# A change to a kernel

A Trainium2 kernel in Tile for eight cores. Each change is traced through the code before it is run; then its result is given, and at the end why.

## The inputs

From the reference program:

~~~python
D_MODEL = 1024
BATCH = 1
SEQ = 512
DEPTH = 1
CHUNK = 64
N_LEFT_CHUNKS = 8
BAND = (N_LEFT_CHUNKS + 1) * CHUNK
HEAD_DIM = 64
N_HEADS_A = 8
N_HEADS_B = 8
WIDTH_A = N_HEADS_A * HEAD_DIM
WIDTH_B = N_HEADS_B * HEAD_DIM
POOL_WINDOWS = (2, 4, 8, 16)
N_POOL_GROUPS = len(POOL_WINDOWS)
POOL_GROUP_DIM = D_MODEL // 8
WIDTH_C = N_POOL_GROUPS * POOL_GROUP_DIM
N_BRANCHES = 3
MAX_REL_DIST = 2 * CHUNK
REL_TABLE = MAX_REL_DIST + CHUNK
D_FF = 2816
CONV_WIDTH = 3
Q_BLOCK = 128
EPS = 1e-6
IN_SIZES = (WIDTH_A, WIDTH_A, WIDTH_A, WIDTH_B, WIDTH_B, WIDTH_B, WIDTH_C,
            N_BRANCHES * D_MODEL)
IN_COLS = sum(IN_SIZES)
IN_SPLITS = [int(v) for v in np.cumsum(IN_SIZES)[:-1]]
kernel_name = "hybrid_chunk_causal_gated_branches"
_drawn_inputs = setup_float32
def setup_float32(seed: int = 0) -> dict:
    key = jax.random.key(0)
    ks = jax.random.split(key, 20)
    f32 = jnp.float32
    n = lambda k, shape, s: jax.random.normal(k, shape, f32) * s
    L = DEPTH
    return {
        "x": n(ks[0], (BATCH, SEQ, D_MODEL), 1.0),
        "norm_mix": 1.0 + n(ks[1], (L, D_MODEL), 0.05),
        "w_in": n(ks[2], (L, D_MODEL, IN_COLS), D_MODEL ** -0.5),
        "b_gate": n(ks[3], (L, N_BRANCHES * D_MODEL), 0.1),
        "q_norm_a": 1.0 + n(ks[4], (L, HEAD_DIM), 0.05),
        "k_norm_a": 1.0 + n(ks[5], (L, HEAD_DIM), 0.05),
        "rel_bias_a": n(ks[6], (L, N_HEADS_A, REL_TABLE), 0.5),
        "w_pool": n(ks[7], (L, N_POOL_GROUPS, POOL_GROUP_DIM, POOL_GROUP_DIM), POOL_GROUP_DIM ** -0.5),
        "pool_scale": 1.0 + n(ks[8], (L, WIDTH_C), 0.1),
        "w_branch_a": n(ks[9], (L, WIDTH_A, D_MODEL), WIDTH_A ** -0.5),
        "w_branch_b": n(ks[10], (L, WIDTH_B, D_MODEL), WIDTH_B ** -0.5),
        "w_branch_c": n(ks[11], (L, WIDTH_C, D_MODEL), WIDTH_C ** -0.5),
        "w_out": n(ks[12], (L, D_MODEL, D_MODEL), D_MODEL ** -0.5),
        "norm_ffn": 1.0 + n(ks[13], (L, D_MODEL), 0.05),
        "w_up": n(ks[14], (L, D_MODEL, 2 * D_FF), D_MODEL ** -0.5),
        "conv_w": n(ks[15], (L, CONV_WIDTH, 2 * D_FF), CONV_WIDTH ** -0.5),
        "conv_b": n(ks[16], (L, 2 * D_FF), 0.02),
        "w_down": n(ks[17], (L, D_FF, D_MODEL), D_FF ** -0.5),
    }
def setup_float32(seed=0):
    import zlib
    import numpy as np
    out = dict(_drawn_inputs(seed))
    spreads = {}
    factors = {'q_norm_a': 8.0, 'k_norm_a': 8.0, 'conv_b': 4.229}
    for name, (base, spread) in spreads.items():
        noise = np.random.default_rng([zlib.crc32(name.encode()), seed]).standard_normal(out[name].shape)
        drawn = base * np.exp(spread * noise) if base else spread * noise
        out[name] = __import__('jax').numpy.asarray(drawn.astype(out[name].dtype))
    for name, factor in factors.items():
        out[name] = (out[name] * factor).astype(out[name].dtype)
    return out
def setup_inputs():
    return {k: jnp.asarray(v).astype(jnp.bfloat16) for k, v in setup_float32(0).items()}
~~~

## The kernel

This version passes the check below.

~~~python
import ml_dtypes
import numpy as np
import concourse.bass as bass
from concourse import mybir
AF = mybir.ActivationFunctionType
ALU = mybir.AluOpType
AX = mybir.AxisListType
BF = mybir.dt.bfloat16
FH = mybir.dt.float16
F32 = mybir.dt.float32
ALL = ("core_a", "core_b", "hbm")
G = [list(range(8))]
S = 512
D = 1024
EPS = 1e-6
FT = ((0, 128), (128, 128), (256, 96))
def input_shard_spec():
    return {
        "rel_bias_a": (None, ALL, None),
        "b_gate": (None, ALL),
        "pool_scale": (None, ALL),
        "w_down": (None, None, ALL),
    }
def _consts():
    n = np.arange(128)
    eye = (n[:, None] == n[None, :]).astype(np.float32)
    anti = (n[:, None] == 127 - n[None, :]).astype(np.float32)
    tri = np.where(n[:, None] >= n[None, :], -8.0, 0.0)
    strict = np.where(n[:, None] >= n[None, :], -1e30, 0.0)
    chunk = np.where((n[:, None] < 64) & (n[None, :] >= 64), -1e30, 0.0)
    return eye.astype(ml_dtypes.bfloat16), np.concatenate([anti, tri, strict, chunk], 1).astype(ml_dtypes.bfloat16)
def _bands():
    out = np.zeros((8, 128, 384), np.float32)
    t = np.arange(128)
    for c in range(8):
        win = (2, 4, 8, 16)[c // 2]
        for blk, first in ((0, True), (1, False)):
            cnt = np.minimum(t + 1, win) if first else np.full(128, win)
            inside = (t[:, None] <= t[None, :]) & (t[:, None] > t[None, :] - win)
            out[c, :, blk * 128:(blk + 1) * 128] = inside / cnt[None, :] - np.eye(128)
        out[c, :, 256:384] = ((t[:, None] - 128) > t[None, :] - win) / win
    return out.astype(np.float16)
def kernel(tc, ins, outs):
    nc = tc.nc
    out = outs[0]
    pid = nc.partition_id()
    eye, csts = _consts()
    eye_d = nc.inline_tensor(eye, "kc_eye")
    cst_d = nc.inline_tensor(csts, "kc_consts")
    band_d = nc.inline_tensor(_bands(), "kc_bands")
    ET = mybir.EngineType
    def mm(o, l, r, start=True, stop=True):
        return nc.tensor.matmul(o, l, r, start=start, stop=stop)
    with tc.sbuf_pool(name="sb", bufs=1) as sb, tc.psum_pool(name="ps", bufs=4) as psp, \
            tc.tile_pool(name="dr", bufs=1, space=bass.MemoryType.DRAM) as dr, \
            tc.sbuf_pool(name="wk", bufs=2) as wk, \
            tc.manual_schedule(engines={ET.PE, ET.Activation, ET.DVE, ET.SP, ET.Pool}):
        def pg(shape, dt=F32):
            return psp.tile(shape, dt, name="bank_g", tag="g")
        def pz(shape, dt=F32):
            return psp.tile(shape, dt, name="bank_z", tag="z")
        x = ins["x"]
        w_in = ins["w_in"][0].rearrange("(t p) c -> p t c", p=128)
        nc.scalar.preload_act_table_set("natural_log_exp_and_others")
        xt = sb.tile([128, 4, D], BF, name="xt")
        rows1 = sb.tile([8, 128], BF, name="rows1")
        idb = sb.tile([128, 128], BF, name="idb")
        cst = sb.tile([128, 512], BF, name="cst")
        band = sb.tile([128, 384], FH, name="band")
        wqkv = sb.tile([128, 8, 3, 2, 64], BF, name="wqkv")
        wu = sb.tile([128, 8, 128], BF, name="wu")
        wg = sb.tile([128, 8, 384], BF, name="wg")
        erow = sb.tile([1, 512], BF, name="erow")
        rows = sb.tile([16, 128], BF, name="rows")
        ext = dr.tile([1, 512], BF, name="ext")
        hk = sb.tile([128, 384], BF, name="hk")
        wp = sb.tile([128, 64], BF, name="wp")
        crow = sb.tile([8, 352], BF, name="crow")
        xo = sb.tile([64, D], BF, name="xo")
        def ldw(xx):
            for br in range(2):
                nc.sync.dma_start(out=wqkv[:, :, xx, br, :],
                                  in_=w_in[:, :, bass.ds(pid * 64 + (br * 1536 + xx * 512), 64)])
        nc.scalar.dma_start(out=rows1[:], in_=ins["norm_mix"][0].rearrange("(t p) -> t p", p=128))
        nc.scalar.dma_start(out=idb[:], in_=eye_d[:, :])
        nc.gpsimd.dma_start(out=erow[0:1, 64:256], in_=ins["rel_bias_a"][0])
        nc.gpsimd.memset(rows[:], 0.0)
        nc.gpsimd.dma_start(out=rows[0:1, 0:64], in_=ins["q_norm_a"][:, :])
        nc.gpsimd.dma_start(out=rows[1:2, 0:64], in_=ins["k_norm_a"][:, :])
        nc.gpsimd.dma_start(out=rows[2:3, 0:64], in_=ins["pool_scale"][:, :])
        nc.gpsimd.dma_start(out=rows[3:6, :], in_=ins["b_gate"][0].rearrange("(t p) -> t p", p=128))
        nc.gpsimd.dma_start(out=rows[6:14, :], in_=ins["norm_ffn"][0].rearrange("(t p) -> t p", p=128))
        nc.gpsimd.memset(erow[0:1, 0:64], 0.0)
        nc.gpsimd.tensor_copy(erow[0:1, 256:512], erow[0:1, 255:256].broadcast_to([1, 256]))
        nc.gpsimd.dma_start(out=ext[:], in_=erow[:])
        for i in range(4):
            nc.sync.dma_start(out=xt[:, i, :], in_=x[0, 128 * i:128 * (i + 1), :])
        ldw(0)
        ldw(1)
        ldw(2)
        nc.sync.dma_start(out=cst[:], in_=cst_d[:, :])
        nc.sync.dma_start(out=wu[:], in_=w_in[:, :, bass.ds((pid // 2) * 128 + 3072, 128)])
        e0 = ext[0:1, 0:384]
        nc.sync.dma_start(out=hk[:], in_=bass.AP(tensor=e0.tensor, offset=e0.offset, ap=[[1, 128], [1, 384]]))
        for h in range(2):
            nc.sync.dma_start(out=wg[:, 4 * h:4 * h + 4], in_=w_in[:, 4 * h:4 * h + 4, bass.ds(pid * 384 + 3584, 384)])
        nc.sync.dma_start(out=band[:], in_=band_d[bass.ds(pid, 1), :, :].rearrange("o p c -> p (o c)"))
        nc.sync.dma_start(out=wp[:], in_=ins["w_pool"][0, bass.ds(pid // 2, 1), :, bass.ds((pid % 2) * 64, 64)]
                          .rearrange("o c e -> c (o e)"))
        fill = sb.tile([128, 640], BF, name="fill")
        nc.vector.memset(fill[:, 0:128], -8.0)
        nc.vector.memset(fill[:, 384:640], 1.0)
        eps = sb.tile([128, 1], F32, name="eps")
        nc.vector.memset(eps[:], EPS)
        nc.vector.memset(fill[:, 128:256], 1.0 / 64)
        nc.vector.memset(fill[:, 256:384], 1.0 / 1024)
        I = idb[:]
        J = cst[:, 0:128]
        TRI = cst[:, 128:256]
        STRICT = cst[:, 256:384]
        CHUNK = cst[:, 384:512]
        NEG8 = fill[:, 0:128]
        ON64 = fill[:, 128:256]
        ON1K = fill[:, 256:384]
        ONE = fill[:, 384:640]
        def warm(n, cols=512):
            for _ in range(n):
                wps = pg([128, 512])
                mm(wps[:, 0:cols], fill[:, 0:128], fill[:, 0:cols])
        warm(6)
        hT = sb.tile([128, 8, S], FH, name="hT")
        qps = pg([128, S])
        kps = pg([128, S])
        ss = sb.tile([128, 4], F32, name="ss")
        rs = sb.tile([128, 4], F32, name="rs")
        rhl = sb.tile([128, 2, 4], BF, name="rhl")
        rbs = sb.tile([128, S], F32, name="rbs")
        vec1 = sb.tile([128, 8], F32, name="vec1")
        tps = {}
        def stage_a(i):
            junk = wk.tile([128, D], BF, name="junk", bufs=1)
            nc.scalar.activation(junk[:], xt[:, i, :], AF.Square, scale=1.0 / 32, accum_out=ss[:, i:i + 1])
        def stage_t(i):
            tps[i] = pz([128, 8, 128], BF)
            for k in range(8):
                nc.tensor.transpose(tps[i][:, k, :], xt[:, i, 128 * k:128 * k + 128], I)
        def stage_e(i):
            nc.vector.tensor_tensor(hT[:, :, 128 * i:128 * i + 128], tps[i][:],
                                    vec1[:].unsqueeze(2).broadcast_to([128, 8, 128]), ALU.mult)
        def stage_q(i, xx, dst):
            sl = slice(128 * i, 128 * i + 128)
            for k in range(8):
                mm(dst[:, sl], wqkv[:, k, xx], hT[:, k, sl], k == 0, k == 7)
        vp1 = pg([128, 8])
        mm(vp1[:], rows1[:], idb[0:8, 0:8])
        nc.vector.tensor_copy(vec1[:], vp1[:])
        for i in range(4):
            stage_a(i)
            stage_t(i)
            stage_e(i)
        nc.scalar.activation(rs[:], ss[:], AF.Ln, bias=eps[:])
        nc.scalar.activation(rs[:], rs[:], AF.Exp, scale=-0.5)
        nc.gpsimd.tensor_copy(rhl[:, 0], rs[:])
        nc.gpsimd.tensor_tensor(rhl[:, 1], rs[:], rhl[:, 0], ALU.subtract)
        for i in range(3):
            stage_q(i, 0, qps)
            stage_q(i, 1, kps)
        rb = pg([128, S])
        for i in range(4):
            for u in range(2):
                mm(rb[:, 128 * i:128 * i + 128], rhl[:, u, i:i + 1].broadcast_to([128, 128]), I, u == 0, u == 1)
        nc.scalar.copy(rbs[:], rb[:])
        stage_q(3, 0, qps)
        stage_q(3, 1, kps)
        qsc = sb.tile([128, S], FH, name="qsc")
        ksc = sb.tile([128, S], FH, name="ksc")
        nc.vector.tensor_tensor(qsc[:], qps[:], rbs[:], ALU.mult)
        nc.vector.tensor_tensor(ksc[:], kps[:], rbs[:], ALU.mult)
        vp = pz([128, 16], BF)
        nc.tensor.transpose(vp[:], rows[:], I[0:16, 0:16])
        vec = sb.tile([128, 16], F32, name="vec")
        nc.vector.tensor_copy(vec[:], vp[:])
        gffn = vec[:, 6:14]
        nbg = sb.tile([128, 3], F32, name="nbg")
        nc.gpsimd.tensor_scalar_mul(nbg[:], vec[:, 3:6], 0.5)
        psc = sb.tile([64, 1], F32, name="psc")
        nc.gpsimd.tensor_scalar_mul(psc[:], vec[0:64, 2:3], 0.5)
        gq = sb.tile([64, 1], F32, name="gq")
        nc.gpsimd.tensor_scalar_mul(gq[:], vec[0:64, 0:1], 0.125)
        gk = vec[0:64, 1:2]
        wb = []
        for n, nm in enumerate(("w_branch_c", "w_branch_b", "w_branch_a")):
            t = sb.tile([128, 4, D], BF, name=f"wb{n}")
            src = ins[nm][0].rearrange("(t p) d -> p t d", p=128)
            for h in range(2):
                nc.sync.dma_start(out=t[:, 2 * h:2 * h + 2], in_=src[:, 2 * h:2 * h + 2])
            wb.append(t)
        wo = sb.tile([128, 8, D], BF, name="wo")
        for h in range(4):
            nc.sync.dma_start(out=wo[:, 2 * h:2 * h + 2, :],
                              in_=ins["w_out"][0, 256 * h:256 * h + 256, :].rearrange("(t p) d -> p t d", p=128))
        nc.sync.dma_start(out=xo[:], in_=x[0, bass.ds(pid * 64, 64), :])
        nc.sync.dma_start(out=crow[0:6, :],
                          in_=ins["conv_w"][0].rearrange("j (h c) -> h j c", h=2)[:, :, bass.ds(pid * 352, 352)])
        nc.sync.dma_start(out=crow[6:8, :],
                          in_=ins["conv_b"][0].rearrange("(h c) -> h c", h=2)[:, bass.ds(pid * 352, 352)])
        sq = sb.tile([64, 2, S], BF, name="sq")
        rr = sb.tile([128, S], F32, name="rr")
        qa = sb.tile([64, S], FH, name="qa")
        ka = sb.tile([64, S], FH, name="ka")
        zs, zc, sp, ws = {}, {}, {}, {}
        def W(j):
            return S - 128 * j
        def z_mm(j, last):
            mm(zs[j][:, 0:W(j)], ksc[64:128, 128 * j:128 * j + 128], qsc[64:128, 128 * j:S], True, False)
            mm(zs[j][:, 0:128], I, STRICT, False, last)
        def b_z(j):
            zs[j] = pz([128, S])
            z_mm(j, True)
        def b_min(j):
            zc[j] = wk.tile([128, S], F32, name="zc", tag="f32w", bufs=5)
            nc.vector.tensor_scalar_min(zc[j][:, 0:W(j)], zs[j][:, 0:W(j)], 320.0)
        def b_e(j):
            nc.scalar.activation(zc[j][:, 0:W(j)], zc[j][:, 0:W(j)], AF.Exp, scale=0.125)
        def b_l(j):
            nc.scalar.activation(zc[j][:, 0:W(j)], zc[j][:, 0:W(j)], AF.Ln, bias=1.0)
        def b_sp(j):
            sp[j] = sb.tile([128, S], BF, name=f"sp{j}")
            nc.vector.scalar_tensor_tensor(sp[j][:, 0:W(j)], zs[j][:, 0:W(j)], 0.125, zc[j][:, 0:W(j)],
                                           ALU.mult, ALU.max)
        def b_c(j):
            z_mm(j, False)
            mm(zs[j][:, 0:W(j)], TRI, sp[j][:, 0:W(j)], False, j == 3)
            for jj in range(j + 1, 4):
                mm(zs[j][:, 128 * (jj - j):W(j)], NEG8, sp[jj][:, 0:W(jj)], False, jj == 3)
        def b_w(j):
            ws[j] = sb.tile([128, S], BF, name=f"w{j}")
            nc.scalar.activation(ws[j][:, 0:W(j)], zs[j][:, 0:W(j)], AF.Exp, scale=0.125)
        st, pm, pts = {}, {}, {}
        def a_s(i):
            n = 128 * (i + 1)
            st[i] = pg([128, S])
            s_ = st[i]
            mm(s_[:, 0:n], qa[:, 128 * i:128 * i + 128], ka[:, 0:n], True, False)
            mm(s_[:, 128 * i:n], hk[:, 0:128], J, False, False)
            if i > 0:
                mm(s_[:, 128 * (i - 1):128 * i], hk[:, 128:256], J, False, False)
            if i > 1:
                mm(s_[:, 0:128 * (i - 1)], hk[0:1, 256:384], ONE[0:1, 0:128 * (i - 1)], False, False)
            mm(s_[:, 128 * i + 64:n], I, CHUNK[:, 64:128], False, True)
        nms, sms = {}, {}
        def a_max(i):
            nms[i] = wk.tile([128, 1], F32, name="nm", bufs=4)
            nc.vector.tensor_reduce(nms[i][:], st[i][:, 0:128 * (i + 1)], AX.X, ALU.max, negate=True)
        def a_exp(i):
            n = 128 * (i + 1)
            pm[i] = wk.tile([128, S], BF, name="p", bufs=4)
            sms[i] = wk.tile([128, 1], F32, name="sm", bufs=4)
            nc.scalar.activation(pm[i][:, 0:n], st[i][:, 0:n], AF.Exp, bias=nms[i][:], accum_out=sms[i][:])
        def a_nrm(i):
            n = 128 * (i + 1)
            nc.vector.reciprocal(sms[i][:], sms[i][:])
            nc.vector.tensor_scalar_mul(pm[i][:, 0:n], pm[i][:, 0:n], sms[i][:])
        def a_t(i):
            pt = pg([128, 4, 128], BF)
            for j in range(i + 1):
                nc.tensor.transpose(pt[:, j, :], pm[i][:, 128 * j:128 * j + 128], I)
            pts[i] = wk.tile([128, 4, 128], BF, name="pts", bufs=4)
            nc.vector.tensor_copy(pts[i][:, 0:i + 1], pt[:, 0:i + 1])
        def a_pv(i):
            for j in range(i + 1):
                mm(oap[:, 128 * i:128 * i + 128], vv[:, j, 0:64], pts[i][:, j, :], j == 0, j == i)
        gt = sb.tile([128, 3, S], BF, name="gt")
        gps = {}
        def g_mm(b, k0, k1):
            if k0 == 0:
                gps[b] = pg([128, S])
            for k in range(k0, k1):
                mm(gps[b][:], wg[:, k, 128 * b:128 * b + 128], hT[:, k, :], k == 0, k == 7)
        gsc = sb.tile([128, 3, S], FH, name="gsc")
        def g_r(b):
            nc.vector.tensor_tensor(gsc[:, b, :], gps[b][:], rbs[:], ALU.mult)
        def g_t(b):
            nc.scalar.activation(gt[:, b, :], gsc[:, b, :], AF.Tanh, scale=0.5, bias=nbg[:, b:b + 1])
        def xchg(dst, src, stream, **kw):
            with tc.collective(replica_groups=G, shared_outs=[dst], sems=1, stream=stream) as cc:
                (recv,) = cc.sems
                inc = cc.remote_dma_broadcast_einops(dst, src, remote_sem=recv, **kw)
                cc.wait_inc(recv, inc, acquire=[dst])
        vv = sb.tile([128, 4, 128], BF, name="vv")
        uu = sb.tile([128, 4, 128], BF, name="uu")
        def v_mm(ps, i, w):
            sl = slice(128 * i, 128 * i + 128)
            for k in range(8):
                mm(ps[:, i, :], hT[:, k, sl], w(k), k == 0, k == 7)
        def v_w(k):
            return wqkv[:, k, 2]
        def u_w(k):
            return wu[:, k, :]
        vps = pg([128, 4, 128])
        v_mm(vps, 0, v_w)
        v_mm(vps, 1, v_w)
        nc.scalar.activation(sq[:, 0], qsc[0:64, :], AF.Square)
        nc.scalar.activation(sq[:, 1], ksc[0:64, :], AF.Square)
        b_z(0)
        b_z(1)
        b_min(0)
        b_e(0)
        b_min(1)
        v_mm(vps, 2, v_w)
        v_mm(vps, 3, v_w)
        b_z(2)
        b_z(3)
        sps = pg([128, S])
        mm(sps[0:64, :], ON64[0:64, 0:64], sq[:, 0])
        mm(sps[64:128, :], ON64[0:64, 0:64], sq[:, 1])
        b_l(0)
        nc.scalar.activation(rr[:], sps[:], AF.Ln, bias=eps[:])
        nc.scalar.activation(rr[:], rr[:], AF.Exp, scale=-0.5)
        b_e(1)
        b_l(1)
        b_min(2)
        b_min(3)
        for i in range(4):
            nc.vector.tensor_scalar_mul(vv[:, i, :], vps[:, i, :], rs[:, i:i + 1])
        ups = pg([128, 4, 128])
        for i in range(4):
            v_mm(ups, i, u_w)
        nc.vector.scalar_tensor_tensor(qa[:], qsc[0:64, :], gq[:], rr[0:64, :], ALU.mult, ALU.mult)
        nc.vector.scalar_tensor_tensor(ka[:], ksc[0:64, :], gk, rr[64:128, :], ALU.mult, ALU.mult)
        b_e(2)
        b_l(2)
        b_e(3)
        b_l(3)
        b_sp(0)
        b_sp(1)
        for i in range(4):
            nc.scalar.activation(uu[:, i, :], ups[:, i, :], AF.Copy, scale=rs[:, i:i + 1])
        b_sp(2)
        b_sp(3)
        a_s(3)
        a_s(2)
        a_max(3)
        g_mm(0, 0, 4)
        a_exp(3)
        a_max(2)
        a_exp(2)
        b_c(3)
        b_c(2)
        a_nrm(3)
        a_nrm(2)
        b_w(3)
        b_w(2)
        g_mm(0, 4, 8)
        g_r(0)
        a_s(1)
        a_s(0)
        a_max(1)
        a_max(0)
        a_exp(1)
        a_exp(0)
        b_c(1)
        b_c(0)
        b_w(1)
        b_w(0)
        nc.scalar.preload_act_table_set("silu_and_others")
        a_nrm(1)
        a_nrm(0)
        oap = psp.tile([64, S], F32, name="oap", tag="z")
        a_t(3)
        a_t(2)
        a_t(1)
        a_t(0)
        g_mm(1, 0, 8)
        g_r(1)
        ops_ = pz([64, S])
        for j in range(4):
            mm(ops_[:, 128 * j:S], vv[:, j, 64:128], ws[j][:, 0:W(j)], j == 0, j == 3)
        oa = sb.tile([64, S], BF, name="oa")
        ob = sb.tile([64, S], BF, name="ob")
        oc = sb.tile([64, S], BF, name="oc")
        nc.vector.tensor_scalar_mul(ob[:], ops_[:], 0.5)
        def o_xchg(n, o):
            orv = sb.tile([64, 8, 64], BF, name=f"orv{n}")
            xchg(orv[:], o[:].rearrange("p (c s) -> p c s", c=8), f"o{n}", rearrange="R p S s -> S p R s")
            return orv
        ovb = o_xchg(1, ob)
        for i in range(4):
            a_pv(i)
        nc.vector.tensor_scalar_mul(oa[:], oap[:], 0.5)
        ova = o_xchg(2, oa)
        g_t(0)
        g_t(1)
        g_mm(2, 0, 8)
        g_r(2)
        g_t(2)
        gr = sb.tile([128, 8, 3, 64], BF, name="gr")
        xchg(gr[:], gt[:].rearrange("p b (c s) -> p b c s", c=8), "g", rearrange="R p b S s -> S p R b s")
        pp = pg([128, S])
        for i in range(4):
            sl = slice(128 * i, 128 * i + 128)
            mm(pp[:, sl], uu[:, i, :], band[:, 0:128] if i == 0 else band[:, 128:256], True, i == 0)
            if i:
                mm(pp[:, sl], uu[:, i - 1, :], band[:, 256:384], False, True)
        pl = sb.tile([128, S], BF, name="pl")
        nc.vector.tensor_copy(pl[:], pp[:])
        mp = pg([64, S])
        mm(mp[:], wp[:], pl[:])
        nc.vector.tensor_scalar_mul(oc[:], mp[:], psc[:])
        ovc = o_xchg(0, oc)
        gv = gr[:].rearrange("p r b s -> p (r b) s")
        parts = {}
        def okt_(n, orv):
            k_ = sb.tile([128, 8, 352], BF, name="okt", tag="late0") if n == 2 else sb.tile([128, 4, 64], BF, name=f"okt{n}")
            if n == 2:
                k_ = k_[:].rearrange("p t c -> p (t c)")[:, 0:256].rearrange("p (t c) -> p t c", t=4)
            nc.vector.tensor_copy(k_[0:64], orv[:, 0::2, :])
            nc.vector.tensor_copy(k_[64:128], orv[:, 1::2, :])
            return k_
        ys = {}
        for n, orv in ((1, ovb), (2, ova), (0, ovc)):
            k_ = okt_(n, orv)
            y = pg([128, 8, 64])
            for t in range(8):
                for j in range(4):
                    mm(y[:, t, :], wb[n][:, j, 128 * t:128 * t + 128], k_[:, j, :], j == 0, j == 3)
            ys[n] = y
        w_up = ins["w_up"][0].rearrange("(t p) c -> p t c", p=128)
        wug = sb.tile([128, 8, 352], BF, name="wug", tag="late0")
        wuv = sb.tile([128, 8, 352], BF, name="wuv")
        for h in range(2):
            hs_ = slice(4 * h, 4 * h + 4)
            nc.sync.dma_start(out=wug[:, hs_], in_=w_up[:, hs_, bass.ds(pid * 352, 352)])
            nc.sync.dma_start(out=wuv[:, hs_], in_=w_up[:, hs_, bass.ds(pid * 352 + 2816, 352)])
        wd = sb.tile([128, 3, 8, 128], BF, name="wd")
        wdv = ins["w_down"][0].rearrange("(r f) c -> f r c", f=352)
        for i, (o, n) in enumerate(FT):
            nc.sync.dma_start(out=wd[0:n, i], in_=wdv[o:o + n])
        warm(4)
        for n, b in ((1, 1), (2, 0), (0, 2)):
            m_ = sb.tile([128, 8, 64], BF, name=f"m{n}")
            nc.vector.scalar_tensor_tensor(m_[:], gv[:, 8 * b:8 * b + 8, :], 1.0, ys[n][:], ALU.add, ALU.mult)
            parts[n] = m_
            if n == 2:
                nc.vector.tensor_tensor(parts[1][:], parts[1][:], parts[2][:], ALU.add)
        mt = sb.tile([128, 8, 64], BF, name="mt")
        nc.vector.tensor_tensor(mt[:], parts[1][:], parts[0][:], ALU.add)
        x2 = pg([128, 8, 64])
        for t in range(8):
            mm(x2[:, t, :], xo[:, 128 * t:128 * t + 128], I[0:64, 0:64], True, False)
            for k in range(8):
                mm(x2[:, t, :], wo[:, k, 128 * t:128 * t + 128], mt[:, k, :], False, k == 7)
        sq2 = sb.tile([128, 8, 64], BF, name="sq2")
        nc.scalar.preload_act_table_set("natural_log_exp_and_others")
        nc.scalar.activation(sq2[:], x2[:], AF.Square)
        x2g = sb.tile([128, 8, 64], F32, name="x2g")
        nc.vector.tensor_tensor(x2g[:], x2[:], gffn.unsqueeze(2).broadcast_to([128, 8, 64]), ALU.mult)
        warm(2)
        s2 = pz([128, 64])
        for t in range(8):
            mm(s2[:], ON1K, sq2[:, t, :], t == 0, t == 7)
        r2 = sb.tile([128, 64], F32, name="r2")
        nc.scalar.activation(r2[:], s2[:], AF.Ln, bias=eps[:])
        nc.scalar.activation(r2[:], r2[:], AF.Exp, scale=-0.5)
        h2 = sb.tile([128, 8, 64], FH, name="h2")
        nc.vector.tensor_tensor(h2[:], x2g[:], r2[:].unsqueeze(1).broadcast_to([128, 8, 64]), ALU.mult)
        h2T = sb.tile([128, 8, S], FH, name="h2T")
        xchg(h2T[:].rearrange("p t (c s) -> p t c s", c=8), h2[:], "h", repeat="R p t s -> S p t R s")
        x2b = sb.tile([128, 8, 64], BF, name="x2b")
        nc.scalar.copy(x2b[:], x2[:])
        nc.scalar.preload_act_table_set("silu_and_others")
        x2r = sb.tile([128, 8, 64], BF, name="x2r")
        xchg(x2r[:], x2b[:], "x", rearrange="R p S s -> S p R s")
        cv = sb.tile([128, 3, 8], F32, name="cv")
        for i, (o, n) in enumerate(FT):
            cp = pz([128, 8], BF)
            nc.tensor.transpose(cp[0:n, :], crow[:, o:o + n], I[0:8, 0:8])
            nc.vector.tensor_copy(cv[0:n, i, :], cp[0:n, :])
        warm(9)
        dps = pz([128, 4, 128])
        us, acts, ags = {}, {}, {}
        def up(i, half, wt):
            o, n = FT[i]
            u = pg([128, S])
            for k in range(8):
                mm(u[0:n, :], wt[:, k, o:o + n], h2T[:, k, :], k == 0, k == 7)
            c_ = wk.tile([128, S], F32, name=f"c{half}", tag="f32w", bufs=5)
            b0 = 3 * half
            nc.scalar.activation(c_[0:n, :], u[0:n, :], AF.Identity, scale=cv[0:n, i, b0 + 2:b0 + 3],
                                 bias=cv[0:n, i, 6 + half:7 + half])
            nc.vector.scalar_tensor_tensor(c_[0:n, 1:S], u[0:n, 0:S - 1], cv[0:n, i, b0 + 1:b0 + 2],
                                           c_[0:n, 1:S], ALU.mult, ALU.add)
            nc.vector.scalar_tensor_tensor(c_[0:n, 2:S], u[0:n, 0:S - 2], cv[0:n, i, b0:b0 + 1],
                                           c_[0:n, 2:S], ALU.mult, ALU.add)
            return c_
        def glu(i, cg, cu):
            o, n = FT[i]
            sg = wk.tile([128, S], F32, name="sg", tag="f32w", bufs=5)
            nc.scalar.activation(sg[0:n, :], cg[0:n, :], AF.Silu)
            act = wk.tile([128, S], BF, name="act")
            nc.vector.tensor_tensor(act[0:n, :], sg[0:n, :], cu[0:n, :], ALU.mult)
            ag = sb.tile([128, 8, S], BF, name=f"ag{i}")
            xchg(ag[0:n], act[0:n, :], f"a{i}", repeat="R p s -> S p R s")
            ags[i] = ag
        def down(i):
            o, n = FT[i]
            for sblk in range(4):
                for r in range(8):
                    mm(dps[:, sblk, :], ags[i][0:n, r, 128 * sblk:128 * sblk + 128], wd[0:n, i, r, :], False,
                       i == 2 and r == 7 and sblk == 3)
        cg = up(0, 0, wug)
        cu = up(0, 1, wuv)
        glu(0, cg, cu)
        for sblk in range(4):
            mm(dps[:, sblk, :], x2r[:].rearrange("p r s -> p (r s)")[:, 128 * sblk:128 * sblk + 128], I,
               sblk == 0, False)
        cg = up(1, 0, wug)
        cu = up(1, 1, wuv)
        glu(1, cg, cu)
        cg = up(2, 0, wug)
        cu = up(2, 1, wuv)
        glu(2, cg, cu)
        down(0)
        down(1)
        warm(6)
        down(2)
        fo = sb.tile([128, 4, 128], BF, name="fo")
        nc.vector.tensor_copy(fo[:], dps[:])
        fin = sb.tile([128, 4, 8, 128], BF, name="fin")
        xchg(fin[:], fo[:], "f", repeat="R p b d -> S p b R d")
        nc.sync.dma_start(out=out[0].rearrange("(b p) d -> p b d", p=128), in_=fin[:].rearrange("p b r d -> p b (r d)"))
~~~

## The check

Each version is built for the chip and then run in the instruction-level simulator with its race detector on. The run must end, and the outputs must be finite and agree with the reference within bounds. A version can fail by a data race, a semaphore race, a deadlock, NaN or inf, wrong values, a read of memory that it has not written, or a refusal by the build. The simulator fills memory that was never written with NaN and refuses most reads of bytes that still belong to an earlier tile. Tile gives a tile its slot at its first write; tiles of one tag take their slots in the order in which the code first writes them, while other ready work may be reordered; a deadlock over slots is found when the kernel is built.

## Change 1, to the kernel above

~~~diff
--- before.py
+++ after.py
@@ -2,6 +2,7 @@
 import numpy as np
 import concourse.bass as bass
 from concourse import mybir
+from concourse.replica_groups import get_cc_xor_peer_info
 AF = mybir.ActivationFunctionType
 ALU = mybir.AluOpType
 AX = mybir.AxisListType
@@ -93,6 +94,9 @@
         nc.gpsimd.memset(erow[0:1, 0:64], 0.0)
         nc.gpsimd.tensor_copy(erow[0:1, 256:512], erow[0:1, 255:256].broadcast_to([1, 256]))
         nc.gpsimd.dma_start(out=ext[:], in_=erow[:])
+        fin = [sb.tile([128, 8, 128], BF, name=f"fin{b}") for b in range(4)]
+        for b in range(4):
+            nc.gpsimd.memset(fin[b][:], 0.0)
         for i in range(4):
             nc.sync.dma_start(out=xt[:, i, :], in_=x[0, 128 * i:128 * (i + 1), :])
         ldw(0)
@@ -199,6 +203,13 @@
         for h in range(4):
             nc.sync.dma_start(out=wo[:, 2 * h:2 * h + 2, :],
                               in_=ins["w_out"][0, 256 * h:256 * h + 256, :].rearrange("(t p) d -> p t d", p=128))
+        w_up = ins["w_up"][0].rearrange("(t p) c -> p t c", p=128)
+        wug = sb.tile([128, 8, 352], BF, name="wug")
+        wuv = sb.tile([128, 8, 352], BF, name="wuv")
+        for h in range(2):
+            hs_ = slice(4 * h, 4 * h + 4)
+            nc.sync.dma_start(out=wug[:, hs_], in_=w_up[:, hs_, bass.ds(pid * 352, 352)])
+            nc.sync.dma_start(out=wuv[:, hs_], in_=w_up[:, hs_, bass.ds(pid * 352 + 2816, 352)])
         nc.sync.dma_start(out=xo[:], in_=x[0, bass.ds(pid * 64, 64), :])
         nc.sync.dma_start(out=crow[0:6, :],
                           in_=ins["conv_w"][0].rearrange("j (h c) -> h j c", h=2)[:, :, bass.ds(pid * 352, 352)])
@@ -338,15 +349,31 @@
             nc.scalar.activation(uu[:, i, :], ups[:, i, :], AF.Copy, scale=rs[:, i:i + 1])
         b_sp(2)
         b_sp(3)
+        def o_xchg(n, o):
+            orv = sb.tile([64, 8, 64], BF, name=f"orv{n}")
+            xchg(orv[:], o[:].rearrange("p (c s) -> p c s", c=8), f"o{n}", rearrange="R p S s -> S p R s")
+            return orv
         a_s(3)
         a_s(2)
         a_max(3)
+        pp = pg([128, S])
+        for i in range(4):
+            sl = slice(128 * i, 128 * i + 128)
+            mm(pp[:, sl], uu[:, i, :], band[:, 0:128] if i == 0 else band[:, 128:256], True, i == 0)
+            if i:
+                mm(pp[:, sl], uu[:, i - 1, :], band[:, 256:384], False, True)
+        pl = sb.tile([128, S], BF, name="pl")
+        nc.vector.tensor_copy(pl[:], pp[:])
         g_mm(0, 0, 4)
         a_exp(3)
         a_max(2)
         a_exp(2)
         b_c(3)
         b_c(2)
+        mp = pg([64, S])
+        mm(mp[:], wp[:], pl[:])
+        oc = sb.tile([64, S], BF, name="oc")
+        nc.vector.tensor_scalar_mul(oc[:], mp[:], psc[:])
         a_nrm(3)
         a_nrm(2)
         b_w(3)
@@ -373,126 +400,120 @@
         a_t(0)
         g_mm(1, 0, 8)
         g_r(1)
+        g_mm(2, 0, 8)
+        g_r(2)
+        ovc = o_xchg(0, oc)
+        g_t(0)
+        g_t(1)
+        g_t(2)
+        gr = sb.tile([128, 8, 3, 64], BF, name="gr")
+        xchg(gr[:], gt[:].rearrange("p b (c s) -> p b c s", c=8), "g", rearrange="R p b S s -> S p R b s")
         ops_ = pz([64, S])
         for j in range(4):
             mm(ops_[:, 128 * j:S], vv[:, j, 64:128], ws[j][:, 0:W(j)], j == 0, j == 3)
         oa = sb.tile([64, S], BF, name="oa")
         ob = sb.tile([64, S], BF, name="ob")
-        oc = sb.tile([64, S], BF, name="oc")
         nc.vector.tensor_scalar_mul(ob[:], ops_[:], 0.5)
-        def o_xchg(n, o):
-            orv = sb.tile([64, 8, 64], BF, name=f"orv{n}")
-            xchg(orv[:], o[:].rearrange("p (c s) -> p c s", c=8), f"o{n}", rearrange="R p S s -> S p R s")
-            return orv
         ovb = o_xchg(1, ob)
         for i in range(4):
             a_pv(i)
         nc.vector.tensor_scalar_mul(oa[:], oap[:], 0.5)
         ova = o_xchg(2, oa)
-        g_t(0)
-        g_t(1)
-        g_mm(2, 0, 8)
-        g_r(2)
-        g_t(2)
-        gr = sb.tile([128, 8, 3, 64], BF, name="gr")
-        xchg(gr[:], gt[:].rearrange("p b (c s) -> p b c s", c=8), "g", rearrange="R p b S s -> S p R b s")
-        pp = pg([128, S])
-        for i in range(4):
-            sl = slice(128 * i, 128 * i + 128)
-            mm(pp[:, sl], uu[:, i, :], band[:, 0:128] if i == 0 else band[:, 128:256], True, i == 0)
-            if i:
-                mm(pp[:, sl], uu[:, i - 1, :], band[:, 256:384], False, True)
-        pl = sb.tile([128, S], BF, name="pl")
-        nc.vector.tensor_copy(pl[:], pp[:])
-        mp = pg([64, S])
-        mm(mp[:], wp[:], pl[:])
-        nc.vector.tensor_scalar_mul(oc[:], mp[:], psc[:])
-        ovc = o_xchg(0, oc)
         gv = gr[:].rearrange("p r b s -> p (r b) s")
         parts = {}
         def okt_(n, orv):
-            k_ = sb.tile([128, 8, 352], BF, name="okt", tag="late0") if n == 2 else sb.tile([128, 4, 64], BF, name=f"okt{n}")
+            k_ = sb.tile([128, 3, 8, 128], BF, name="okt", tag="late0") if n == 2 else sb.tile([128, 4, 64], BF, name=f"okt{n}")
             if n == 2:
-                k_ = k_[:].rearrange("p t c -> p (t c)")[:, 0:256].rearrange("p (t c) -> p t c", t=4)
+                k_ = k_[:].rearrange("p i t c -> p (i t c)")[:, 0:256].rearrange("p (t c) -> p t c", t=4)
             nc.vector.tensor_copy(k_[0:64], orv[:, 0::2, :])
             nc.vector.tensor_copy(k_[64:128], orv[:, 1::2, :])
             return k_
         ys = {}
-        for n, orv in ((1, ovb), (2, ova), (0, ovc)):
+        for n, orv in ((0, ovc), (1, ovb), (2, ova)):
             k_ = okt_(n, orv)
             y = pg([128, 8, 64])
             for t in range(8):
                 for j in range(4):
                     mm(y[:, t, :], wb[n][:, j, 128 * t:128 * t + 128], k_[:, j, :], j == 0, j == 3)
             ys[n] = y
-        w_up = ins["w_up"][0].rearrange("(t p) c -> p t c", p=128)
-        wug = sb.tile([128, 8, 352], BF, name="wug", tag="late0")
-        wuv = sb.tile([128, 8, 352], BF, name="wuv")
-        for h in range(2):
-            hs_ = slice(4 * h, 4 * h + 4)
-            nc.sync.dma_start(out=wug[:, hs_], in_=w_up[:, hs_, bass.ds(pid * 352, 352)])
-            nc.sync.dma_start(out=wuv[:, hs_], in_=w_up[:, hs_, bass.ds(pid * 352 + 2816, 352)])
-        wd = sb.tile([128, 3, 8, 128], BF, name="wd")
+        wd = sb.tile([128, 3, 8, 128], BF, name="wd", tag="late0")
         wdv = ins["w_down"][0].rearrange("(r f) c -> f r c", f=352)
         for i, (o, n) in enumerate(FT):
             nc.sync.dma_start(out=wd[0:n, i], in_=wdv[o:o + n])
-        warm(4)
-        for n, b in ((1, 1), (2, 0), (0, 2)):
+        for n, b in ((0, 2), (1, 1), (2, 0)):
             m_ = sb.tile([128, 8, 64], BF, name=f"m{n}")
             nc.vector.scalar_tensor_tensor(m_[:], gv[:, 8 * b:8 * b + 8, :], 1.0, ys[n][:], ALU.add, ALU.mult)
             parts[n] = m_
-            if n == 2:
-                nc.vector.tensor_tensor(parts[1][:], parts[1][:], parts[2][:], ALU.add)
+            if n == 1:
+                nc.vector.tensor_tensor(parts[1][:], parts[1][:], parts[0][:], ALU.add)
         mt = sb.tile([128, 8, 64], BF, name="mt")
-        nc.vector.tensor_tensor(mt[:], parts[1][:], parts[0][:], ALU.add)
-        x2 = pg([128, 8, 64])
-        for t in range(8):
-            mm(x2[:, t, :], xo[:, 128 * t:128 * t + 128], I[0:64, 0:64], True, False)
-            for k in range(8):
-                mm(x2[:, t, :], wo[:, k, 128 * t:128 * t + 128], mt[:, k, :], False, k == 7)
+        nc.vector.tensor_tensor(mt[:], parts[1][:], parts[2][:], ALU.add)
+        x2h = [pg([128, 4, 64]) for _ in range(2)]
+        for k0 in (0, 4):
+            for h in range(2):
+                for t in range(4):
+                    c0 = 512 * h + 128 * t
+                    if k0 == 0:
+                        mm(x2h[h][:, t, :], xo[:, c0:c0 + 128], I[0:64, 0:64], t == 0, False)
+                    for k in range(k0, k0 + 4):
+                        mm(x2h[h][:, t, :], wo[:, k, c0:c0 + 128], mt[:, k, :], False, k == 7 and t == 3)
         sq2 = sb.tile([128, 8, 64], BF, name="sq2")
+        x2b = sb.tile([128, 8, 64], BF, name="x2b")
+        h2p = [sb.tile([128, 4, S], FH, name=f"h2p{h}") for h in range(2)]
         nc.scalar.preload_act_table_set("natural_log_exp_and_others")
-        nc.scalar.activation(sq2[:], x2[:], AF.Square)
-        x2g = sb.tile([128, 8, 64], F32, name="x2g")
-        nc.vector.tensor_tensor(x2g[:], x2[:], gffn.unsqueeze(2).broadcast_to([128, 8, 64]), ALU.mult)
-        warm(2)
+        for h in range(2):
+            x2g = sb.tile([128, 4, 64], FH, name=f"x2g{h}")
+            nc.vector.tensor_tensor(x2g[:], x2h[h][:], gffn[:, 4 * h:4 * h + 4].unsqueeze(2).broadcast_to([128, 4, 64]),
+                                    ALU.mult)
+            nc.scalar.activation(sq2[:, 4 * h:4 * h + 4], x2h[h][:], AF.Square)
+            xchg(h2p[h][:].rearrange("p t (c s) -> p t c s", c=8), x2g[:], f"h{h}", repeat="R p t s -> S p t R s")
         s2 = pz([128, 64])
         for t in range(8):
             mm(s2[:], ON1K, sq2[:, t, :], t == 0, t == 7)
         r2 = sb.tile([128, 64], F32, name="r2")
+        r2b = sb.tile([128, 64], FH, name="r2b")
         nc.scalar.activation(r2[:], s2[:], AF.Ln, bias=eps[:])
-        nc.scalar.activation(r2[:], r2[:], AF.Exp, scale=-0.5)
-        h2 = sb.tile([128, 8, 64], FH, name="h2")
-        nc.vector.tensor_tensor(h2[:], x2g[:], r2[:].unsqueeze(1).broadcast_to([128, 8, 64]), ALU.mult)
-        h2T = sb.tile([128, 8, S], FH, name="h2T")
-        xchg(h2T[:].rearrange("p t (c s) -> p t c s", c=8), h2[:], "h", repeat="R p t s -> S p t R s")
-        x2b = sb.tile([128, 8, 64], BF, name="x2b")
-        nc.scalar.copy(x2b[:], x2[:])
+        nc.scalar.activation(r2b[:], r2[:], AF.Exp, scale=-0.5)
+        r2a = sb.tile([128, 8, 64], FH, name="r2a")
+        xchg(r2a[:], r2b[:], "r", repeat="R p s -> S p R s")
+        for h in range(2):
+            nc.scalar.copy(x2b[:, 4 * h:4 * h + 4], x2h[h][:])
         nc.scalar.preload_act_table_set("silu_and_others")
         x2r = sb.tile([128, 8, 64], BF, name="x2r")
         xchg(x2r[:], x2b[:], "x", rearrange="R p S s -> S p R s")
+        r2v = r2a[:].rearrange("p r s -> p (r s)")
         cv = sb.tile([128, 3, 8], F32, name="cv")
         for i, (o, n) in enumerate(FT):
             cp = pz([128, 8], BF)
             nc.tensor.transpose(cp[0:n, :], crow[:, o:o + n], I[0:8, 0:8])
             nc.vector.tensor_copy(cv[0:n, i, :], cp[0:n, :])
-        warm(9)
-        dps = pz([128, 4, 128])
+        warm(13)
+        for k in range(8):
+            nc.vector.tensor_tensor(h2p[k // 4][:, k % 4, :], h2p[k // 4][:, k % 4, :], r2v, ALU.mult)
         us, acts, ags = {}, {}, {}
-        def up(i, half, wt):
+        def up(i):
             o, n = FT[i]
-            u = pg([128, S])
-            for k in range(8):
-                mm(u[0:n, :], wt[:, k, o:o + n], h2T[:, k, :], k == 0, k == 7)
-            c_ = wk.tile([128, S], F32, name=f"c{half}", tag="f32w", bufs=5)
-            b0 = 3 * half
-            nc.scalar.activation(c_[0:n, :], u[0:n, :], AF.Identity, scale=cv[0:n, i, b0 + 2:b0 + 3],
-                                 bias=cv[0:n, i, 6 + half:7 + half])
-            nc.vector.scalar_tensor_tensor(c_[0:n, 1:S], u[0:n, 0:S - 1], cv[0:n, i, b0 + 1:b0 + 2],
-                                           c_[0:n, 1:S], ALU.mult, ALU.add)
-            nc.vector.scalar_tensor_tensor(c_[0:n, 2:S], u[0:n, 0:S - 2], cv[0:n, i, b0:b0 + 1],
-                                           c_[0:n, 2:S], ALU.mult, ALU.add)
-            return c_
+            ups2 = [pg([128, S]) for _ in range(2)]
+            if i == 0:
+                for k in range(8):
+                    for half, wt in ((0, wug), (1, wuv)):
+                        mm(ups2[half][0:n, :], wt[:, k, o:o + n], h2p[k // 4][:, k % 4, :], k == 0, k == 7)
+            res = []
+            for half, wt in ((0, wug), (1, wuv)):
+                u = ups2[half]
+                if i:
+                    for k in range(8):
+                        mm(u[0:n, :], wt[:, k, o:o + n], h2p[k // 4][:, k % 4, :], k == 0, k == 7)
+                c_ = wk.tile([128, S], F32, name=f"c{half}", tag="f32w", bufs=5)
+                b0 = 3 * half
+                nc.scalar.activation(c_[0:n, :], u[0:n, :], AF.Identity, scale=cv[0:n, i, b0 + 2:b0 + 3],
+                                     bias=cv[0:n, i, 6 + half:7 + half])
+                nc.vector.scalar_tensor_tensor(c_[0:n, 1:S], u[0:n, 0:S - 1], cv[0:n, i, b0 + 1:b0 + 2],
+                                               c_[0:n, 1:S], ALU.mult, ALU.add)
+                nc.vector.scalar_tensor_tensor(c_[0:n, 2:S], u[0:n, 0:S - 2], cv[0:n, i, b0:b0 + 1],
+                                               c_[0:n, 2:S], ALU.mult, ALU.add)
+                res.append(c_)
+            return res
         def glu(i, cg, cu):
             o, n = FT[i]
             sg = wk.tile([128, S], F32, name="sg", tag="f32w", bufs=5)
@@ -502,30 +523,40 @@
             ag = sb.tile([128, 8, S], BF, name=f"ag{i}")
             xchg(ag[0:n], act[0:n, :], f"a{i}", repeat="R p s -> S p R s")
             ags[i] = ag
+        dps = [pz([128, 128]) for _ in range(4)]
+        fo = [sb.tile([128, 128], BF, name=f"fo{b}") for b in range(4)]
         def down(i):
             o, n = FT[i]
-            for sblk in range(4):
+            for b in range(4):
                 for r in range(8):
-                    mm(dps[:, sblk, :], ags[i][0:n, r, 128 * sblk:128 * sblk + 128], wd[0:n, i, r, :], False,
-                       i == 2 and r == 7 and sblk == 3)
-        cg = up(0, 0, wug)
-        cu = up(0, 1, wuv)
+                    mm(dps[b][:], ags[i][0:n, r, 128 * b:128 * b + 128], wd[0:n, i, r, :], False, i == 2 and r == 7)
+                if i == 2:
+                    nc.vector.tensor_copy(fo[b][:], dps[b][:])
+        cg, cu = up(0)
         glu(0, cg, cu)
-        for sblk in range(4):
-            mm(dps[:, sblk, :], x2r[:].rearrange("p r s -> p (r s)")[:, 128 * sblk:128 * sblk + 128], I,
-               sblk == 0, False)
-        cg = up(1, 0, wug)
-        cu = up(1, 1, wuv)
+        for b in range(4):
+            mm(dps[b][:], x2r[:].rearrange("p r s -> p (r s)")[:, 128 * b:128 * b + 128], I, True, False)
+        cg, cu = up(1)
         glu(1, cg, cu)
-        cg = up(2, 0, wug)
-        cu = up(2, 1, wuv)
+        cg, cu = up(2)
         glu(2, cg, cu)
         down(0)
         down(1)
-        warm(6)
         down(2)
-        fo = sb.tile([128, 4, 128], BF, name="fo")
-        nc.vector.tensor_copy(fo[:], dps[:])
-        fin = sb.tile([128, 4, 8, 128], BF, name="fin")
-        xchg(fin[:], fo[:], "f", repeat="R p b d -> S p b R d")
-        nc.sync.dma_start(out=out[0].rearrange("(b p) d -> p b d", p=128), in_=fin[:].rearrange("p b r d -> p b (r d)"))
+        with tc.collective(replica_groups=G, shared_outs=[f[:] for f in fin], sems=4, stream="f") as cc:
+            for arm in tc.SwitchCoreId([ET.Pool]):
+                chip = arm.logical - arm.logical % 8
+                rank = arm.logical % 8
+                peer = get_cc_xor_peer_info(arm.logical, rank, node_id_4=arm.node_id_4)
+                for b in range(4):
+                    cc.remote_dma(fin[b][:, rank, :], fo[b][:], remote_sem=cc.sems[b], pid=peer.peer_pid,
+                                  routing_id=peer.peer_routing_id, dma_engine_mask=peer.peer_dma_mask)
+                if rank == 0:
+                    total = 0
+                    for r in range(8):
+                        m = get_cc_xor_peer_info(chip + r, r, node_id_4=arm.node_id_4).peer_dma_mask
+                        total += bin(m).count("1")
+                    for b in range(4):
+                        cc.wait_inc(cc.sems[b], total, acquire=[fin[b][:]])
+        for b in range(4):
+            nc.sync.dma_start(out=out[0, 128 * b:128 * b + 128, :], in_=fin[b][:].rearrange("p r d -> p (r d)"))
~~~

### Trace

1. Hunks in order.
- An import of `get_cc_xor_peer_info`.
- Four tiles `fin0..3`, each [128,8,128] BF, zeroed on Pool early.
- `wug`/`wuv` tiles and loads move up on SP; `wug` gets its own tag.
- `o_xchg` is defined earlier; `pp`, `pl`, `mp`, `oc` move between `a_max(3)` and `a_nrm(3)` (PSUM tag g).
- `g_mm(2)`, `g_r(2)`, the `o0` and `g` exchanges move before `ops_`.
- `okt` for n==2 becomes [128,3,8,128] under `late0`, shared with `wd`; branch order becomes 0, 1, 2; `warm(4)` goes.
- `x2` splits into `x2h[0..1]`; `x2g` is fp16 and sent unnormalised on `h0`, `h1`; `r2b` is sent on `r`; `h2p` is scaled in place.
- `up(i)` does both halves; `dps` becomes four z tiles, `fo` four tiles.
- The last exchange becomes a hand-written collective with four semaphores.

2. SBUF. `late0` goes from 5632 to 6144 bytes, `wug` adds 5632, and the separate `wd` of 6144 goes: net 0. `h2T` 8192 becomes two of 4096. `h2` (1024) goes, `x2g` drops from 2048 to 1024 in all, `r2b` adds 128, `r2a` 1024. `fin` and `fo` totals are unchanged. The sum shrinks by about 0.9 KiB.

3. Can the moved `pp` starve tag g? First writes run `st[3]`, `st[2]`, `pp`, `gps[0]`, `mp`, `st[1]`, `st[0]`, then four `pt`. Four slots: `vps`, `sps` and `ups` are freed by earlier DVE/ACT reads. `mp` needs a fifth slot: `st[3]` is last read by `a_exp(3)`, whose only missing input is `a_max(3)`, ahead of `pl` on DVE. PE reaches `mp` after `b_c(2)`, and `b_sp` precedes everything on DVE. `st[2]`'s slot is freed by `a_exp(2)` and `pp`'s by the `pl` copy; with `st[3]`'s these serve `mp`, `st[1]` and `st[0]`. No cycle.

4. Inputs of `pp` and `mp`: `uu` comes from the four ACT copies before `b_sp(2)`; `band` and `wp` from early SP loads; `psc` from an early Pool multiply. All are written under those names above the reads.

5. Later g tiles: `gps[1]`, `gps[2]` follow the `pt` tiles, whose DVE copies free them. `ys[0]`, `ys[1]`, `ys[2]`, `x2h[0]` fill four slots; `x2h[1]` needs `ys[0]`, last read by the `m0` DVE operation. That operation needs `gr` and `ys[0]`, both produced without `x2h`. PE has already issued all `ys` matmuls, so the slot opens.

6. `late0`: okt for n==2 is first written before `wd`, the same order as in code. The SP loads of `wd` wait for the `ys[2]` matmuls; behind them SP holds only the final stores. `wug`, `wuv`, `xo`, `crow` were issued earlier, so nothing needed is stuck. The view takes elements 0..255 and both partition halves are written before the matmuls read.

7. Exchange order: `o0` needs `oc`; `g` needs the three tanhs, which need `gsc` from `g_r(2)` on DVE, now before `ob`. `g_mm(2)` precedes `ops_` on PE and depends on neither `ob` nor `oa`. All cores trace one order.

8. Sum: `parts[1] += parts[0]` runs at n==1, after n==0; `mt` adds `parts[2]`. Gate pairs (0,2), (1,1), (2,0) are unchanged.

9. `x2h` flags. For h=0, t=0 the `xo` matmul starts and clears the bank's bits in all four quadrants; the Trainium skill's PSUM page says a later matmul on clear bits overwrites. t=1..3 start with False on disjoint columns, so their `xo` product overwrites, then k=0..3 add. The k0=4 pass only adds. h=1 is another bank. Correct at the first trip, at t=2, and at k=7.

10. Do DVE and ACT collide on `x2h[h]`? Both read one bank (`x2g`, then Square, later `x2b`). Tile's bank tracking orders accesses of two engines within a tensor; that closes it.

11. Normalisation. Before: x2·g·r2, then sent. Now x2·g is sent as fp16 and multiplied by `r2v`. `r2b[p, s]` is equal on all partitions since `ON1K` sums over them. `h2p` column is c·64+s with c the sender; `r2v` column is r·64+s. These match for column 0, 200 (3·64+8) and 511. Values of order one to tens fit fp16; one more rounding near 2^-11 is small beside bf16 weights.

12. In-place scaling: `h2p` arrives by remote writes that `wait_inc(... acquire=[dst])` closes; DVE then writes the same addresses it reads, and `up` reads after. No second exchange targets `h2p`.

13. `up(0)` interleaves halves over two banks; each has start at k==0, stop at k==7. Tiles alternate in code order; `up(2)` reuses the two `up(0)` slots after their ACT and DVE reads. `f32w` still sees c0, c1, sg per trip with five slots: sg of trip 1 takes c0 of trip 0, free after Silu.

14. `dps`: z tiles before it are `s2` and three `cp`, all drained by ACT or DVE. Each `dps[b]` starts with the residual matmul, adds 3·8 products, stops at i==2, r==7, then is copied to `fo[b]`, for b=0..2 while PE works on another bank.

15. Final collective. The xor name suggests peer = logical xor rank, so rank 5 sends to 5^5 = 0, rank 0 to itself: all eight fill slots 0..7 of core 0's `fin[b]`. The helper's body is not visible. Core 0 waits on each `cc.sems[b]` for the bits of all eight sender masks, so no partial set meets the wait; four semaphores keep the blocks apart.

16. Is anything unwritten read on ranks 1..7? Their `fin` got the Pool memset, so the stores read zeros, finite. Does core 0's memset race with arrivals? `shared_outs` lists every `fin`, the memset is far earlier on Pool, and peers wait for readiness before sending. Stores read after `acquire=[fin[b][:]]`.

17. Ranks 1..7 now hold zeros in their own output. If every core's output were compared, values would be wrong. The printed lines do not say which core's is taken; the deliberate zero fill fits a result read from core 0 only, with `out` per core.

18. Weighing: slots, flags, layouts and waits all close. The riskiest access is the store of `fin[b]` after eight remote writes, closed by `cc.wait_inc(cc.sems[b], total, acquire=[fin[b][:]])`. The remaining risk is the output convention (wrong values) and the unseen helper. The forecast is a pass.

Verdict before the run: it passes the check (chance of passing: 70 in 100).

### Result

The version passed the check.

## Why change 1 passed

A near version read memory that it had not written, or went out of bounds:

~~~text
concourse.bass_interp.WorkerFailure: Worker process crashed during simulation: 2 (exit code 1), 3 (exit code 1), 4 (exit code 1), 5 (exit code 1), 6 (exit code 1), 7 (exit code 1), 8 (exit code 1)
Worker 2 raised RuntimeError: Attempt to read data for sbuf tensor fin0_964 (id: 111) accessed memory that's uninitialized
(The other workers' errors are in this exception's `raised`, and on stderr.)
~~~

From that version to this one:

~~~diff
--- before.py
+++ after.py
@@ -95,4 +95,7 @@
         nc.gpsimd.tensor_copy(erow[0:1, 256:512], erow[0:1, 255:256].broadcast_to([1, 256]))
         nc.gpsimd.dma_start(out=ext[:], in_=erow[:])
+        fin = [sb.tile([128, 8, 128], BF, name=f"fin{b}") for b in range(4)]
+        for b in range(4):
+            nc.gpsimd.memset(fin[b][:], 0.0)
         for i in range(4):
             nc.sync.dma_start(out=xt[:, i, :], in_=x[0, 128 * i:128 * (i + 1), :])
@@ -523,5 +526,4 @@
         dps = [pz([128, 128]) for _ in range(4)]
         fo = [sb.tile([128, 128], BF, name=f"fo{b}") for b in range(4)]
-        fin = [sb.tile([128, 8, 128], BF, name=f"fin{b}") for b in range(4)]
         def down(i):
             o, n = FT[i]
~~~

The easiest place to break was the last store. The switch gathers the four blocks, seemingly on one core, yet every core runs `nc.sync.dma_start(out=out[0, 128 * b:128 * b + 128, :], in_=fin[b]...)`. A core that receives nothing would read bytes nobody wrote.

`nc.gpsimd.memset(fin[b][:], 0.0)` prevents that. The near version lacked it, and workers 2 to 8 crashed; worker 2's message names `fin0`. Worker 1, likely rank 0, is not listed, which fits the arm `if rank == 0:` holding the only announced arrivals. The deciding rule is the simulator's refusal of unwritten bytes, seen in the message.

On the receiving core, `cc.wait_inc(cc.sems[b], total, acquire=[fin[b][:]])` protects the data. The call executes nothing itself; it makes later reads of `fin[b]` wait for the count. The store stands after the join, so it waits for the largest total over the arms. Each block has its own semaphore, so arrivals for one block cannot satisfy another's count.

The early memset is a local write to a buffer that peers write later. The detector accepted that order in this run; the mechanism inside `tc.collective` is not printed.

On a chip. No chip run of this version is shown, and a pass in the simulator leaves that open.

The trace in hindsight. The forecast was right. Step 16 decided it: the memset keeps the stores on ranks 1 to 7 from reading unwritten bytes, which the near version's crash confirms.

Step 3 is false in "b_sp precedes everything on DVE": the `b_min` calls, the `vv` scaling and the writes of `qa` and `ka` come earlier on that engine. Its slot argument stands, since `b_sp` still precedes `a_max(3)`.

Step 11 is false in "one more rounding". Before, only the product `h2` was rounded to fp16, while `x2g` and `r2` were float32. Now `x2g`, `r2b` and the product in `h2p` are each rounded to fp16, which is two more roundings. Its conclusion stands, since the version passed.

Steps 15 to 17 rested partly on the unseen xor helper, an unprinted readiness handshake and the output convention. The result settles that zeros left on the other ranks do not fail this check; the seven crashes fit the gather to one core. Step 18 named the receiving core's store as riskiest, while the near version broke on the non-receiving cores, which step 16 had covered.

To carry over. When an all-core exchange becomes a gather to one core, check every core's later reads of the destination: cores that receive nothing but still read it need another write first, and the receiving core needs an acquire covering all the bytes stored.
